# A change to a kernel

A Trainium2 kernel in raw Bass. Each change is traced through the code before it is run; then its result is given, and at the end why.

## The inputs

From the reference program:

~~~python
D_MODEL = 1024
BATCH = 1
SEQ = 1024
DEPTH = 1
PLE_DIM = 256
N_HEADS = 16
N_KV_HEADS = 2
HEAD_DIM = 64
GROUP = N_HEADS // N_KV_HEADS
ATTN_WIDTH = N_HEADS * HEAD_DIM
KV_WIDTH = N_KV_HEADS * HEAD_DIM
CONV_WIDTH = D_MODEL
CONV_KERNEL = 31
WINDOW = 128
BLOCK = 128
ROPE_DIM = HEAD_DIM // 4
ROPE_THETA = 500000.0
N_BRANCH = 2
EPS = 1e-6
MAX_POS_OFFSET = 1024
COL_SIZES = (CONV_WIDTH, CONV_WIDTH, CONV_WIDTH,
             ATTN_WIDTH, KV_WIDTH, KV_WIDTH, ATTN_WIDTH,
             D_MODEL, D_MODEL)
IN_WIDTH = sum(COL_SIZES)
kernel_name = "hybrid_conformer_conv_swa_sink_gated_merge"
_drawn_inputs = setup_inputs
def setup_inputs(seed: int = 0) -> dict:
    key = jax.random.key(seed)
    ks = jax.random.split(key, 20)
    f32 = jnp.float32
    x = jax.random.normal(ks[0], (BATCH, SEQ, D_MODEL), f32)
    p = jax.random.normal(ks[1], (DEPTH, BATCH, SEQ, PLE_DIM), f32)
    offsets = jax.random.randint(ks[2], (BATCH, 1), 0, MAX_POS_OFFSET, dtype=jnp.int32)
    positions = offsets + jnp.arange(SEQ, dtype=jnp.int32)[None, :]
    w_in = jax.random.normal(ks[3], (DEPTH, D_MODEL, IN_WIDTH), f32) * D_MODEL ** -0.5
    ln_pre = 1.0 + 0.05 * jax.random.normal(ks[4], (DEPTH, D_MODEL), f32)
    ln_post = 1.0 + 0.05 * jax.random.normal(ks[5], (DEPTH, D_MODEL), f32)
    w_dw = jax.random.normal(ks[6], (DEPTH, CONV_KERNEL, CONV_WIDTH), f32) * CONV_KERNEL ** -0.5
    b_dw = 0.02 * jax.random.normal(ks[7], (DEPTH, CONV_WIDTH), f32)
    conv_ln_g = 1.0 + 0.05 * jax.random.normal(ks[8], (DEPTH, CONV_WIDTH), f32)
    conv_ln_b = 0.02 * jax.random.normal(ks[9], (DEPTH, CONV_WIDTH), f32)
    w_pw = jax.random.normal(ks[10], (DEPTH, CONV_WIDTH, CONV_WIDTH), f32) * CONV_WIDTH ** -0.5
    sinks = 0.5 * jax.random.normal(ks[11], (DEPTH, N_HEADS), f32)
    w_br_conv = jax.random.normal(ks[12], (DEPTH, CONV_WIDTH, D_MODEL), f32) * CONV_WIDTH ** -0.5
    w_br_attn = jax.random.normal(ks[13], (DEPTH, ATTN_WIDTH, D_MODEL), f32) * ATTN_WIDTH ** -0.5
    w_out = jax.random.normal(ks[14], (DEPTH, D_MODEL, D_MODEL), f32) * D_MODEL ** -0.5
    w_ple_gate = jax.random.normal(ks[15], (DEPTH, D_MODEL, D_MODEL), f32) * D_MODEL ** -0.5
    w_ple_proj = jax.random.normal(ks[16], (DEPTH, PLE_DIM, D_MODEL), f32) * PLE_DIM ** -0.5
    return {"x": x, "p": p, "positions": positions, "w_in": w_in, "ln_pre": ln_pre,
            "ln_post": ln_post, "w_dw": w_dw, "b_dw": b_dw, "conv_ln_g": conv_ln_g,
            "conv_ln_b": conv_ln_b, "w_pw": w_pw, "sinks": sinks, "w_br_conv": w_br_conv,
            "w_br_attn": w_br_attn, "w_out": w_out, "w_ple_gate": w_ple_gate,
            "w_ple_proj": w_ple_proj}
def setup_inputs(seed=0):
    import zlib
    import numpy as np
    out = dict(_drawn_inputs(seed))
    spreads = {}
    factors = {'conv_ln_b': 4.323, 'sinks': 8.0}
    for name, (base, spread) in spreads.items():
        noise = np.random.default_rng([zlib.crc32(name.encode()), seed]).standard_normal(out[name].shape)
        drawn = base * np.exp(spread * noise) if base else spread * noise
        out[name] = __import__('jax').numpy.asarray(drawn.astype(out[name].dtype))
    for name, factor in factors.items():
        out[name] = (out[name] * factor).astype(out[name].dtype)
    return out
~~~

## The kernel

This version passes the check below. Parts that the changes do not touch are left out, as marked.

~~~python
from contextlib import ExitStack
import concourse.bass as bass
from concourse import mybir
F32 = mybir.dt.float32
F32R = mybir.dt.float32r
I32 = mybir.dt.int32
U32 = mybir.dt.uint32
ALU = mybir.AluOpType
ACT = mybir.ActivationFunctionType
AX_X = mybir.AxisListType.X
P = 128
D = 1024
S = 1024
KT = D // P
HALF = 512
PLE_KT = 2
# ... lines 17 to 19 left out
NB = S // P
HD = 64
# ... lines 22 to 30 left out
D0 = 50
# ... lines 32 to 34 left out
H0 = 82
I0 = 98
TILES = 114
WTILES = 98
PLE_STEPS = 2
FIRST = PLE_KT * P
# ... lines 41 to 45 left out
def build(nc, dram):
    with ExitStack() as ctx:
        def sem(name):
            return ctx.enter_context(nc.semaphore(name))
        KB = 1024
        start = (nc.sbuf_base + 31) // 32 * 32
        RA, RB, RC, RD, RE = (start + 32 * KB * j for j in range(5))
        W = start + 160 * KB
        G = W + 24 * KB
        def at(name, shape, dt, offset):
            return nc.alloc_sbuf_tensor_at(name, [P] + shape, dt, offset=offset)
        h_hi = at("h_hi", [KT, S], F32R, RA)
        h_lo = at("h_lo", [KT, S], F32R, RB)
        ple_out = at("ple_out", [KT, S], F32, RB)
        conv = at("conv", [KT, S], F32, RC)
        qo = at("qo", [KT, S], F32, RD)
        p_raw = at("p_raw", [PLE_KT, S], F32, RD)
        p_hi = at("p_hi", [PLE_KT, S], F32R, RD + 8 * KB)
# ... lines 64 to 69 stand in the diff
        sin_t = at("sin_t", [S], F32, RE + 16 * KB)
        rtmp = at("rtmp", [S], F32, RE + 20 * KB)
        v_t = at("v_t", [S], F32, RE + 24 * KB)
        k_raw = at("k_raw", [S], F32, RE + 28 * KB)
        probs = [at(f"probs{g}", [HEADS // 2, P], F32, RE + KB * (24, 12)[g]) for g in range(2)]
        pt_all = at("pt_all", [2, HALF], F32, RE + 16 * KB)
        pt_prev = at("pt_prev", [2, HALF], F32, RE + 20 * KB)
        vstep = at("vstep", [NB - 1, P], F32, RE + 28 * KB)
        o_hi = at("o_hi", [KT, S], F32R, RE)
# ... lines 79 to 84 left out
        m_hi = at("m_hi", [KT, S], F32R, RB)
        m_lo = at("m_lo", [KT, S], F32R, RA)
        wout = at("wout", [KT, S], F32, RC)
        x1_hi = at("x1_hi", [KT, S], F32R, RE)
        x1_lo = at("x1_lo", [KT, S], F32R, RD)
        result = at("result", [KT, S], F32, RA)
        ple_all = at("ple_all", [KT, S], F32, RB)
        w_raw = at("w_raw", [2, KT * P], F32, W)
        w_hi = at("w_hi", [2, KT * P], F32R, W + 8 * KB)
        w_lo = at("w_lo", [2, KT * P], F32R, W + 16 * KB)
        tanh_t = at("tanh_t", [S], F32, G)
        diag = at("diag", [NB, P], F32, G)
        diag_ln = at("diag_ln", [NB, P], F32, G + 4 * KB)
        x_ring = at("x_ring", [4, HALF], F32, G + 4 * KB)
        ring = at("ring", [2, S], F32, G + 4 * KB)
        work = at("work", [S], F32, G + 12 * KB)
        square = at("square", [HALF], F32, G + 14 * KB)
        sums = at("sums", [S], F32, G + 16 * KB)
        ident = at("ident", [P], F32, G + 20 * KB)
        ones = at("ones", [P], F32, G + 20 * KB + 512)
# ... lines 105 to 116 left out
        psg = ctx.enter_context(nc.psum_tensor("psg", [P, 2, S], F32))
        psb = ctx.enter_context(nc.psum_tensor("psb", [P, 4, HALF], F32))
        consts_loaded = sem("consts_loaded")
        masks_loaded = sem("masks_loaded")
        w_first_loaded = sem("w_first_loaded")
        w_first_hi = sem("w_first_hi")
# ... lines 123 to 129 stand in the diff
        w_lo_ready = sem("w_lo_ready")
        tile_done = sem("tile_done")
        ps_free = [sem("ps_free0"), sem("ps_free1")]
        spilled = [sem("spilled0"), sem("spilled1")]
        ple_spilled = [sem(f"ple_spilled{k}") for k in range(KT)]
        gate_loaded = [sem("gate_loaded0"), sem("gate_loaded1")]
        tanh_ready = sem("tanh_ready")
# ... lines 137 to 141 left out
        p_hi_ready = sem("p_hi_ready")
        p_lo_ready = sem("p_lo_ready")
        ang_ready = sem("ang_ready")
        sin_ready = sem("sin_ready")
        sq_ready = sem("sq_ready")
        sq_used = sem("sq_used")
# ... lines 148 to 152 left out
        bcast_done = sem("bcast_done")
        full_ready = sem("full_ready")
# ... lines 155 to 186 left out
        XT, PT, WALL, COLS, CONST, POS, SINKS, OUT = (dram[n] for n in (
            "xT", "pT", "weights", "cols", "masks", "positions", "sinks_b", "outT"))
        GATES, PLE = dram["gates"], dram["ple"]
        banks01 = psb[:, 0:2, :].rearrange("p b s -> p (b s)")
# ... lines 191 to 195 left out
        def col(name, k):
            return cols[:, k + COL[name]:k + COL[name] + 1]
        class Chain:
# ... lines 199 to 204 left out
                self.eng.wait_ge(self.s, self.base + self.n)
            def enter(self, i, per, first=0):
                self.before, self.per = self.base + self.n, per
                self.base, self.n = (i - first) * per + self.before, 0
            def leave(self, times):
# ... lines 210 to 216 stand in the diff
            return (2 * m, 2 * m + 1) if m < KT // 2 else ()
        def norm_beside(m):
            return ((0,), (1, 2), (3,), (4, 5), (6,), (7,), (), ())[m]
        block = ctx.enter_context(nc.Block())
        @block.sync
        def _(sp):
            def load_weights(step, slot, need=None):
# ... lines 224 to 245 stand in the diff
                with sp.Fori(0, KT // 2) as i:
                    for j in range(2):
                        load_weights(i * 2 + (tiles + PLE_STEPS + j), j, i * 2 + (first + j + 1))
            def store(h, m):
                sp.wait_ge(out_ready[h], m + 1)
                sp.dma_start(OUT[:, m, h * HALF:(h + 1) * HALF],
                             result[:, m, h * HALF:(h + 1) * HALF]).then_inc(stored, 16)
# ... lines 253 to 256 left out
            sp.wait_ge(stored, 16 * 2 * KT)
        @block.tensor
        def _(pe):
            def product(slot, rhs_hi, rhs_lo, ready=None, kts=KT, wslot=0, wk=0, halves=(0, 1), beside=None):
                for k in range(kts):
                    if beside is not None:
                        beside(k)
                    if ready is not None:
                        pe.wait_ge(lo_ready, ready + k + 1)
                    passes = ((w_hi, rhs_hi), (w_lo, rhs_hi), (w_hi, rhs_lo))
                    for n, (w, r) in enumerate(passes):
                        for h in halves:
                            mm = nc.tensor.matmul(psg[:, slot, h * HALF:(h + 1) * HALF],
# ... lines 270 to 273 left out
            def first_pair():
                order = [(0, 0)] + [(slot, k - slot) for k in range(1, KT - 2) for slot in range(2)]
                order += [(0, KT - 2), (0, KT - 1)] + [(1, k) for k in range(KT - 3, KT)]
                for slot, k in order:
# ... lines 278 to 282 left out
                    for n, (w, r) in enumerate(((w_hi, h_hi), (w_lo, h_hi), (w_hi, h_lo))):
                        for h in range(2):
                            mm = nc.tensor.matmul(psg[:, slot, h * HALF:(h + 1) * HALF], w[:, slot, k * P:(k + 1) * P],
                                                  r[:, k, h * HALF:(h + 1) * HALF],
                                                  start=(k == 0 and n == 0), stop=(k == KT - 1 and n == 2))
                    if k == KT - 1:
                        mm.then_inc(tile_done, 1)
            def tile(a2, j, rhs_hi, rhs_lo, ready=None, halves=(0, 1), beside=None):
                pe.wait_ge(w_lo_ready, a2 * 2 + (j + PLE_STEPS + 1))
                pe.wait_ge(ps_free[j], a2 + 4)
                product(j, rhs_hi, rhs_lo, ready, wslot=j, halves=halves, beside=beside)
# ... lines 294 to 297 left out
            def late_pair(first, rhs_hi, rhs_lo, ready, half):
                cols_h = slice(half * HALF, (half + 1) * HALF)
                order = [(0, k) for k in range(KT - 1)] + [(1, 0), (1, 1), (1, 2), (0, KT - 1)]
                order += [(1, k) for k in range(3, KT)]
                for slot, k in order:
                    if k == 0:
                        pe.wait_ge(w_lo_ready, first + slot + PLE_STEPS + 1)
                        pe.wait_ge(ps_free[slot], first // 2 + 4)
                    if slot == 0:
                        pe.wait_ge(lo_ready, ready + k + 1)
                    for n, (w, r) in enumerate(((w_hi, rhs_hi), (w_lo, rhs_hi), (w_hi, rhs_lo))):
                        mm = nc.tensor.matmul(psg[:, slot, cols_h], w[:, slot, k * P:(k + 1) * P], r[:, k, cols_h],
# ... lines 310 to 323 stand in the diff
                pe.wait_ge(ready, count)
                for c in blocks:
# ... lines 326 to 356 stand in the diff
            ple_tile(1)
            ple_tile(2)
            pe.wait_ge(ps_free[0], 1)
            ple_tile(3)
# ... lines 361 to 372 stand in the diff
            def turn_values(k):
                if k != 1:
                    return
                pe.wait_ge(ps_free[1], 4 + V_TILE // 2 + 1)
                for c in range(NB):
                    mm = nc.tensor.transpose(psb[:, 2 + c // 4, (c % 4) * P:(c % 4 + 1) * P], v_t[:, c * P:(c + 1) * P], ident[:])
                mm.then_inc(v_turned, 1)
            tile(Q0 // 2, 0, h_hi, h_lo)
            tile(Q0 // 2, 1, h_hi, h_lo, beside=turn_values)
            pairs(Q0 + 2, C0, h_hi, h_lo)
            def scores(p, jp):
# ... lines 384 to 392 left out
                for j2 in range(2):
                    for par in range(2):
                        rows = slice(par * HD, par * HD + HD)
                        lo = P if n == 0 else 0
                        mm = nc.tensor.matmul(psb[:, 2 * jp + par, j2 * 2 * P + lo:(j2 + 1) * 2 * P],
# ... lines 398 to 400 left out
            def turn(p, jp):
# ... lines 402 to 408 left out
                for h in range(4):
                    mm = nc.tensor.transpose(turn_bank[:, h * P:(h + 1) * P], probs[g][:, 4 * jp + h, :], ident[:])
                mm.then_inc(turned, 1)
            def outputs(p, jp):
# ... lines 413 to 421 left out
                for par in range(2):
                    mm = nc.tensor.matmul(out_bank[par * HD:(par + 1) * HD, jp * 2 * P:(jp + 1) * 2 * P], vkeys[:, n, gs],
# ... lines 424 to 430 left out
            def attention(p):
                n, h = divmod(p, 2)
                t = C0 + n
                half = slice(h * HALF, (h + 1) * HALF)
# ... lines 435 to 447 left out
                for k in range(KT):
                    if k in (1, 4) and p > 0:
                        turn(p - 1, k // 4)
                    for m, (w, r) in enumerate(((w_hi, h_hi), (w_lo, h_hi), (w_hi, h_lo))):
                        mm = nc.tensor.matmul(psg[:, 0, half], w[:, t % 2, k * P:(k + 1) * P], r[:, k, half],
                                              start=(k == 0 and m == 0), stop=(k == KT - 1 and m == 2))
                mm.then_inc((half_done, tile_done)[h], 1)
# ... lines 455 to 462 left out
            def conv_mean(k):
# ... lines 464 to 466 left out
                for h in range(2):
                    mm = nc.tensor.matmul(psb[:, h, :], ones[:], sums[:, h * HALF:(h + 1) * HALF], start=True, stop=True)
                mm.then_inc(mean_done, 1)
            outputs(2 * NB - 2, 0)
            outputs(2 * NB - 2, 1)
            pe.wait_ge(half_free, NB)
            pe.wait_ge(ps_free[1], D0 // 2 + 4)
            tile(D0 // 2, 0, h_hi, h_lo, beside=attention_end)
            pe.wait_ge(o_ready, 2 * NB)
# ... lines 476 to 491 stand in the diff
        def _(pool):
            own = Chain(pool, pool_own)
            nc.gpsimd.memset(ones[:], 1.0).then_inc(init_done, 1)
            own.step(nc.gpsimd.memset(expo[:], -0.5))
            pool.wait_ge(init_done, 1)
            own.wait()
            own.step(nc.gpsimd.tensor_tensor(rstd[:], ones[:, 0:NB], expo[:], ALU.pow))
            def rsqrt(n, c=slice(0, NB)):
# ... lines 500 to 506 stand in the diff
            own.wait()
            nc.gpsimd.tensor_scalar(cos_t[:], cos_t[:], -2.0, 1.0, ALU.mult, ALU.add).then_inc(trig_ready, 1)
# ... lines 509 to 517 stand in the diff
                act.nop(nofuse=True)
            def high(a2, j):
                act.wait_ge(w_loaded[j % 2], (a2 + j // 2) * 16 + 32)
                act.wait_ge(tile_done, a2 * 2 + (j + KT - 1))
                nc.scalar.activation(w_hi[:, j % 2, :], w_raw[:, j % 2, :], ACT.Copy).then_inc(w_hi_ready, 1)
            def product_done(a2, j):
                act.wait_ge(tile_done, a2 * 2 + (j + KT + 1))
            def read_out(a2, j):
                act.wait_ge(ps_free[j], a2 + 5)
            def split_high(dst, k, src, scale=1.0):
                settled()
# ... lines 529 to 590 stand in the diff
                product_done(a2, 0)
                act.wait_ge(ps_free[1], i * 2 + 3)
                nc.scalar.activation(tanh_t[:], psg[:, 0, :], ACT.Tanh, scale=0.5).then_inc(ps_free[0], 1)
                high(a2, 2)
                high(a2, 3)
                product_done(a2, 2)
                if not first:
                    act.wait_ge(spilled[0], i * 16)
                nc.scalar.activation(ring[:, 0, :], psg[:, 0, :], ACT.Tanh, scale=0.5).then_inc(ps_free[0], 1)
# ... lines 600 to 605 left out
                nc.scalar.activation(ring[:, 1, :], psg[:, 1, :], ACT.Tanh, scale=0.5).then_inc(ps_free[1], 1)
# ... lines 607 to 667 left out
            def gate_half(p):
                n, h = divmod(p, 2)
                half = slice(h * HALF, (h + 1) * HALF)
# ... lines 671 to 712 left out
            def square_conv(c):
# ... lines 714 to 716 left out
                nc.scalar.activation(ring[:, c % 2, :], conv[:, c, :], ACT.Square).then_inc(sq_made, 1)
            for m in range(KT):
                a2, j = (D0 + m) // 2, m % 2
                product_done(a2, j)
                act.wait_ge(full_ready, m + KT)
                nc.scalar.activation(tanh_t[:], psg[:, j, :], ACT.Tanh, scale=0.5).then_inc(tanh_ready, 1)
                high(a2, j + 2)
                act.wait_ge(full_ready, m + (KT + 1))
# ... lines 725 to 728 left out
            def load_gate(r, slot, a2):
                act.wait_ge(ps_free[slot], a2 + 4)
                act.dma_start(ring[:, slot, :], GATES[:, r, :]).then_inc(gate_loaded[slot], 16)
            def norm_tanh(k):
                act.wait_ge(ln_scaled, k + 1)
                if k >= 2:
                    act.wait_ge(ln_full, k - 1)
                nc.scalar.activation((tanh_t, work)[k % 2][:], conv[:, k, :], ACT.Tanh, bias=half_b[:, k:k + 1],
                                     scale=half_g[:, k:k + 1]).then_inc(ln_tanh, 1)
# ... lines 738 to 744 stand in the diff
                if m == 0:
                    act.wait_ge(tile_done, E0 + KT)
                for k in norm_beside(m):
                    norm_tanh(k)
# ... lines 749 to 753 left out
            with act.Fori(0, KT // 2) as i:
# ... lines 755 to 761 left out
            with act.Fori(0, KT // 2) as i:
                a2 = i + G0 // 2
                for j in range(2):
# ... lines 765 to 767 left out
                    act.wait_ge(full_ready, m + (2 * KT + 1))
# ... lines 769 to 773 left out
            def w_out_tile(a2, j, m, h):
                half = slice(h * HALF, (h + 1) * HALF)
# ... lines 776 to 781 left out
            def x1_high(h, k):
                half = slice(h * HALF, (h + 1) * HALF)
# ... lines 784 to 787 left out
            def gate_tile(a2, j, m, h, more=True):
                half = slice(h * HALF, (h + 1) * HALF)
# ... lines 790 to 800 left out
            for m in range(KT):
# ... lines 802 to 804 left out
                if m == 1:
                    for k in (0, KT // 2):
                        act.dma_start(ple_all[:, k:k + KT // 2, :], PLE[:, k:k + KT // 2, :]).then_inc(ple_loaded, 16)
# ... lines 808 to 813 left out
        def _(dve):
            own = Chain(dve, vec)
            stt = nc.vector.scalar_tensor_tensor
            def product_done(a2, j):
                dve.wait_ge(tile_done, a2 * 2 + (j + KT + 1))
            def low(step, slot):
                dve.wait_ge(w_hi_ready, step + 1)
                nc.vector.tensor_tensor(w_lo[:, slot, :], w_raw[:, slot, :], w_hi[:, slot, :].bitcast(F32),
                                        ALU.subtract).then_inc(w_lo_ready, 1)
            def tile_low(t):
                low(t + PLE_STEPS, t % 2)
            def split_low(dst, hi, k, src, count, scale=1.0):
                dve.wait_ge(hi_ready, count)
                stt(dst[:, k, :], src, scale, hi[:, k, :].bitcast(F32), ALU.mult, ALU.subtract).then_inc(lo_ready, 1)
# ... lines 828 to 877 stand in the diff
            own.step(nc.vector.tensor_scalar(cos_t[:], v_t[:], cols[:, COL_INV:COL_INV + 1], None, ALU.mult))
            own.wait()
            own.step(nc.vector.tensor_scalar(sin_t[:], cos_t[:], 0.15915494309189535, MAGIC, ALU.mult, ALU.add))
            own.wait()
            own.step(nc.vector.tensor_scalar(sin_t[:], sin_t[:], MAGIC, None, ALU.subtract))
            tile_low(2)
            for part in TWO_PI:
                own.wait()
                own.step(stt(cos_t[:], sin_t[:], -part, cos_t[:], ALU.mult, ALU.add))
            own.wait()
            nc.vector.tensor_scalar(cos_t[:], cos_t[:], 3.1415925, -3.1415925, ALU.min, ALU.max).then_inc(ang_ready, 1)
            dve.wait_ge(tile_done, KT)
            nc.vector.memset(u[0][:, 0:PAD], 0.0)
            nc.vector.memset(u[1][:, 0:PAD], 0.0).then_inc(conv_done, 1)
            def conv_input(i):
# ... lines 893 to 896 left out
                stt(u[i % 2][:, PAD:], tanh_t[:], 1.0, psg[:, 1, :], ALU.add, ALU.mult).then_inc(ps_free[1], 1)
            def add_to_mean(i):
                dve.wait_ge(conv_done, i + 2)
                dve.wait_ge(csum_done, i + 1)
                nc.vector.tensor_tensor(sums[:], sums[:], conv[:, i, :], ALU.add).then_inc(csum_done, 1)
            def conv_steps():
                for i in range(KT):
                    def tap(j):
                        return cols[:, COL_TAPS + i * TAPS + j:COL_TAPS + i * TAPS + j + 1]
                    acc, src = conv[:, i, :], u[i % 2]
# ... lines 907 to 999 left out
            def gate_half(p):
                n, h = divmod(p, 2)
                half = slice(h * HALF, (h + 1) * HALF)
# ... lines 1003 to 1013 left out
            nc.vector.tensor_tensor(vstep[:], vkeys[:, 0:NB - 1, :], vkeys[:, 1:NB, :], ALU.subtract).then_inc(vstep_ready, 1)
# ... lines 1015 to 1028 left out
            mask_turned(2 * NB - 1, 0)
            mask_turned(2 * NB - 1, 1)
            def centre(c):
                dve.wait_ge(mean_done, 1)
                stt(conv[:, c, :], banks01, -1.0 / D, conv[:, c, :], ALU.mult, ALU.add).then_inc(centred, 1)
            def add_to_variance(c):
                dve.wait_ge(sq_made, c + 1)
                dve.wait_ge(var_summed, c + 1)
                nc.vector.tensor_tensor(sums[:], sums[:], ring[:, c % 2, :], ALU.add).then_inc(var_summed, 1)
            own.wait()
# ... lines 1039 to 1046 stand in the diff
                dve.wait_ge(ps_free[j], a2 + 5)
                nc.vector.tensor_tensor(qo[:, m, :], qo[:, m, :], work[:], ALU.mult).then_inc(full_ready, 1)
                if m < KT // 2:
                    centre(2 * m)
                    centre(2 * m + 1)
                split_low(o_lo, o_hi, m, qo[:, m, :], m + (KT + 1), 0.5)
                if m < KT // 2:
# ... lines 1054 to 1060 stand in the diff
                own.step(nc.vector.tensor_scalar(conv[:, k, :], conv[:, k, :], col("ln_g", k), col("ln_b", k), ALU.mult, ALU.add))
                own.wait()
                stt(conv[:, k, :], (tanh_t, work)[k % 2][:], 1.0, conv[:, k, :], ALU.add, ALU.mult).then_inc(ln_full, 1)
            def c_low(k):
                split_low(c_lo, c_hi, k, conv[:, k, :], k + (2 * KT + 1), 0.5)
# ... lines 1066 to 1068 left out
            for m in range(KT):
# ... lines 1070 to 1080 left out
                stt(merged[:, m, :], ring[:, j, :], 1.0, psg[:, j, :], ALU.add, ALU.mult).then_inc(ps_free[j], 1)
                tile_low(E0 + m + 2)
            c_low(KT - 1)
            with dve.Fori(0, KT // 2) as i:
                for j in range(2):
# ... lines 1086 to 1088 left out
                    nc.vector.tensor_tensor(work[:], psg[:, j, :], ring[:, j, :], ALU.mult).then_inc(ps_free[j], 1)
                    low(i * 2 + (j + F0 + 2 + PLE_STEPS), j)
                    split_low(y_lo, y_hi, m, work[:], m + (3 * KT + 1), 0.5)
            with dve.Fori(0, KT // 2) as i:
                for j in range(2):
                    m = i * 2 + j
                    gate(i + G0 // 2, j, i + 9)
                    dve.wait_ge(full_ready, m + 2 * KT)
                    stt(work[:], ring[:, j, :], 1.0, psg[:, j, :], ALU.add, ALU.mult).then_inc(ps_free[j], 1)
                    dve.wait_ge(ps_free[j], i + (G0 // 2 + 5))
                    nc.vector.tensor_tensor(merged[:, m, :], merged[:, m, :], work[:], ALU.add).then_inc(full_ready, 1)
                    low(i * 2 + (j + G0 + 2 + PLE_STEPS), j)
                    split_low(m_lo, m_hi, m, merged[:, m, :], m + (4 * KT + 1), 0.5)
            own.step(nc.vector.memset(sums[:], 0.0))
            own.wait()
            def add_square(a2, j, m, h):
                half = slice(h * HALF, (h + 1) * HALF)
                dve.wait_ge(ps_free[j], a2 + 5)
                dve.wait_ge(sq_used, m + (h + 1) * KT)
# ... lines 1108 to 1114 stand in the diff
                nc.vector.tensor_tensor(wout[:, k, half], wout[:, k, half], x_ring[:, k % 4, :], ALU.add).then_inc(full_ready, 1)
            def x1_low(h, k):
                half = slice(h * HALF, (h + 1) * HALF)
                dve.wait_ge(hi_ready, (5 + h) * KT + k + 1)
                nc.vector.tensor_tensor(x1_lo[:, k, half], wout[:, k, half], x1_hi[:, k, half].bitcast(F32),
                                        ALU.subtract).then_inc(lo_ready, 1)
# ... lines 1121 to 1125 left out
            def gate_tiles(h, ms):
                half = slice(h * HALF, (h + 1) * HALF)
                for m in ms:
                    dve.wait_ge(ps_free[m % 2], (I0 + h * KT + m) // 2 + 5)
                    own.step(stt(result[:, m, half], result[:, m, half], 1.0, ple_all[:, m, half], ALU.add, ALU.mult))
                own.wait()
                for m in ms:
                    stt(result[:, m, half], result[:, m, half], 0.5, wout[:, m, half], ALU.mult, ALU.add).then_inc(out_ready[h], 1)
            with dve.Fori(0, KT // 2) as i:
                for j in range(2):
                    add_square(i + H0 // 2, j, i * 2 + j, 0)
# ... lines 1137 to 1151 stand in the diff
            for m in range(KT):
                if m < KT - 2:
                    tile_low(I0 + KT + m + 2)
                if early_gates(m):
                    gate_tiles(0, early_gates(m))
                gate_tiles(1, (m,))
SHAPES = {"xT": [P, KT, S], "pT": [P, PLE_KT, S], "weights": [P, PLE_STEPS + WTILES, KT * P], "cols": [P, NCOL],
          "masks": [P, 3, P], "positions": [P, S], "sinks_b": [P, HEADS]}
def kernel(x, p, positions, w_in, ln_pre, ln_post, w_dw, b_dw, conv_ln_g, conv_ln_b,
# ... lines 1161 to 1169 left out
    first = np.stack([glu, val, gconv, gattn], axis=2).reshape(P, 4 * KT, KT * P)
# ... lines 1171 to 1180 left out
    part, free = np.arange(P)[:, None], np.arange(P)[None, :]
# ... lines 1182 to 1192 left out
    dram = {n: nc.dram_tensor(n, SHAPES[n], mybir.dt.from_np(a.dtype), kind="ExternalInput").ap() for n, a in arrays.items()}
    dram["gates"] = nc.dram_tensor("gates", [P, 3 * KT, S], F32, kind="Internal").ap()
    dram["ple"] = nc.dram_tensor("ple", [P, KT, S], F32, kind="Internal").ap()
    dram["outT"] = nc.dram_tensor("outT", [P, KT, S], F32, kind="ExternalOutput").ap()
# ... lines 1197 to 1200 left out
~~~

## The check

Each version is built for the chip and then run in the instruction-level simulator with its race detector on. The run must end, and the outputs must be finite and agree with the reference within bounds. A version can fail by a data race, a semaphore race, a deadlock, NaN or inf, wrong values, a read of memory that it has not written, or a refusal by the build. The simulator fills memory that was never written with NaN and refuses most reads of bytes that still belong to an earlier tile. The race detector takes semaphore waits and drains, with what follows from them, as order. Queue order serves between TensorE's matmuls and transposes, except in the row-tile case below; on another engine it does not order a compute instruction's write after an earlier compute instruction's read, whatever the distance. It also counts as data races, when nothing orders them, two engines on one PSUM bank and 32-partition quadrant, reads included; two matmuls from different row tiles of one tiling mode into one bank and quadrant; and two Pool instructions in which different Q7 cores both read or both write the same 16 partitions, the cores being counted from each operand's start partition. A wait on an engine's compute instruction covers its earlier compute instructions. Most reads of SBUF or PSUM bytes last written under another tensor's name are refused, padding included.

## Change 1, to the kernel above

~~~diff
--- before.py
+++ after.py
@@ -64,6 +64,9 @@
         p_lo = at("p_lo", [PLE_KT, S], F32R, RD + 16 * KB)
         u_size = (4 * (PAD + S) + 31) // 32 * 32
         u = [at(f"u{j}", [PAD + S], F32, RD + 32 * KB - u_size * (2 - j)) for j in range(2)]
+        wp_raw = at("wp_raw", [PLE_STEPS, KT * P], F32, RE)
+        wp_hi = at("wp_hi", [PLE_STEPS, KT * P], F32R, RE + 8 * KB)
+        wp_lo = at("wp_lo", [PLE_STEPS, KT * P], F32R, RE + 16 * KB)
         kdup = at("kdup", [2, S], F32, RE)
         vkeys = at("vkeys", [NB, P], F32, RE + 8 * KB)
         cos_t = at("cos_t", [S], F32, RE + 12 * KB)
@@ -123,7 +126,7 @@
         w_first_lo = sem("w_first_lo")
         ple_free = sem("ple_free")
         pos_loaded = sem("pos_loaded")
-        p_loaded = [sem("p_loaded0"), sem("p_loaded1")]
+        p_loaded = [sem(f"p_loaded{n}") for n in range(3)]
         x_loaded = [sem(f"x_loaded{k}") for k in range(KT)]
         w_loaded = [sem("w_loaded0"), sem("w_loaded1")]
         w_hi_ready = sem("w_hi_ready")
@@ -210,7 +213,11 @@
                 assert self.n == self.per, (self.n, self.per)
                 self.base, self.n = self.before + self.per * times, 0
         def ple_slot(t):
-            return (0, 1, None, 0, 1, None, 0, 1)[t]
+            return (0, 1, None, 0, 1, None, 0, None)[t]
+        def ple_freed(t):
+            slot = ple_slot(t)
+            return ple_free if slot is None else ps_free[slot]
+        P_PARTS = ((0, slice(0, HALF)), (0, slice(HALF, S)), (1, slice(0, S)))
         def x1_beside(m):
             return ((), (0, 1), (2,), (3,), (4,), (5,), (6,), (7,))[m]
         def early_gates(m):
@@ -224,22 +231,31 @@
                 if need is not None:
                     sp.wait_ge(w_lo_ready, need)
                 sp.dma_start(w_raw[:, slot, :], WALL[:, step, :]).then_inc(w_loaded[slot], 16)
-            sp.dma_start(w_raw[:, 0, 0:FIRST], WALL[:, 0, 0:FIRST]).then_inc(w_first_loaded, 16)
-            for k in range(PLE_KT):
-                sp.dma_start(p_raw[:, k, :], PT[:, k, :]).then_inc(p_loaded[k], 16)
-            sp.dma_start(w_raw[:, 0, FIRST:], WALL[:, 0, FIRST:]).then_inc(w_loaded[0], 16)
+            sp.dma_start(wp_raw[:, 0, 0:FIRST], WALL[:, 0, 0:FIRST]).then_inc(w_first_loaded, 16)
+            sp.dma_start(wp_raw[:, 0, FIRST:], WALL[:, 0, FIRST:]).then_inc(w_loaded[0], 16)
             for k in range(4):
                 sp.dma_start(conv[:, k, :], XT[:, k, :]).then_inc(x_loaded[k], 16)
-            load_weights(1, 1)
+            sp.dma_start(wp_raw[:, 1, :], WALL[:, 1, :]).then_inc(w_loaded[1], 16)
             for k in range(4, KT):
                 sp.dma_start(conv[:, k, :], XT[:, k, :]).then_inc(x_loaded[k], 16)
             sp.dma_start(ident[:], CONST[:, 0, :]).then_inc(consts_loaded, 16)
             sp.dma_start(cols[:], COLS).then_inc(consts_loaded, 16)
+            load_weights(PLE_STEPS, 0)
+            load_weights(PLE_STEPS + 1, 1)
             sp.dma_start(upper[:], CONST[:, 1, :]).then_inc(masks_loaded, 16)
             sp.dma_start(upper_q[:], CONST[:, 2, :]).then_inc(masks_loaded, 16)
             sp.dma_start(sinks[:], SINKS).then_inc(masks_loaded, 16)
             sp.dma_start(k_raw[:].bitcast(I32), POS).then_inc(pos_loaded, 16)
-            with sp.Fori(0, H0 // 2) as i:
+            def spill_ple(t):
+                sp.wait_ge(ple_freed(t), (1, 1, 1, 2, 4, 2, 4, 3)[t])
+                sp.dma_start(PLE[:, t, :], ple_out[:, t, :]).then_inc(ple_spilled[t], 16)
+            for t in range(6):
+                spill_ple(t)
+            load_weights(PLE_STEPS + 2, 0, PLE_STEPS + 1)
+            load_weights(PLE_STEPS + 3, 1, PLE_STEPS + 2)
+            spill_ple(6)
+            spill_ple(7)
+            with sp.Fori(2, H0 // 2) as i:
                 for j in range(2):
                     load_weights(i * 2 + (PLE_STEPS + j), j, i * 2 + (j + 1))
             for first, tiles in ((H0, H0), (H0 + KT, H0), (I0, H0 + KT), (I0 + KT, H0 + KT)):
@@ -310,14 +326,14 @@
                                               start=(k == 0 and n == 0), stop=(k == KT - 1 and n == 2))
                     if k == KT - 1:
                         mm.then_inc(tile_done, 1)
-            def norm_pair(first, rhs_hi, rhs_lo, ready, half, n):
-                blocks = (range(NB // 2), range(NB // 2, NB))[n - 3]
+            def norm_pair(first, rhs_hi, rhs_lo, ready, half, h):
+                blocks = (range(NB // 2), range(NB // 2, NB))[h]
                 def sum_squares(k):
                     if k == 4:
-                        mean_square(sq_used, (n - 1) * KT, blocks)
+                        mean_square(sq_used, (h + 2) * KT, blocks)
                 def roots(k):
                     if k == 1:
-                        broadcast(n, (n - 3,))
+                        broadcast(h + 4, (h,))
                 tile(first // 2, 0, rhs_hi, rhs_lo, ready, (half,), sum_squares)
                 tile(first // 2, 1, rhs_hi, rhs_lo, None, (half,), roots)
             def mean_square(ready, count, blocks=range(NB), bank=2):
@@ -326,31 +342,34 @@
                     mm = nc.tensor.matmul(psb[:, bank, c:c + 1], sums[:, c * P:(c + 1) * P], ones[:, 0:1],
                                           start=True, stop=True)
                 mm.then_inc(msq_done, 1)
-            def broadcast(n, banks=(0, 1), source=diag):
+            def broadcast(n, banks=(0, 1), source=diag, first=0):
                 pe.wait_ge(diag_ready, n)
                 dg = source[:].rearrange("p c q -> p (c q)")
-                for h, bank in enumerate(banks):
+                for h, bank in enumerate(banks, first):
                     mm = nc.tensor.matmul(psb[:, bank, :], ones[:], dg[:, h * HALF:(h + 1) * HALF], start=True, stop=True)
                 mm.then_inc(bcast_done, 1)
+            def ple_step(t, k):
+                slot = ple_slot(t)
+                cols_k = slice(((t % 4) * PLE_KT + k) * P, ((t % 4) * PLE_KT + k + 1) * P)
+                for n, (w, r) in enumerate(((wp_hi, p_hi), (wp_lo, p_hi), (wp_hi, p_lo))):
+                    if t == 0 and n == 1 and k == 0:
+                        pe.wait_ge(w_first_lo, 1)
+                    for h in range(2):
+                        if t == 0 and n == 0:
+                            pe.wait_ge(p_hi_ready, 3 if k == 1 else h + 1)
+                        if t == 0 and n == 2:
+                            pe.wait_ge(p_lo_ready, 3 if k == 1 else h + 1)
+                        out = psb[:, 2 + h, :] if slot is None else psg[:, slot, h * HALF:(h + 1) * HALF]
+                        mm = nc.tensor.matmul(out, w[:, t // 4, cols_k], r[:, k, h * HALF:(h + 1) * HALF],
+                                              start=(k == 0 and n == 0), stop=(k == PLE_KT - 1 and n == 2))
+                if k == PLE_KT - 1:
+                    mm.then_inc(tile_done, 1)
             def ple_tile(t):
-                slot = ple_slot(t)
                 for k in range(PLE_KT):
-                    if t == 6 and k == 1:
-                        broadcast(1)
-                    cols_k = slice(((t % 4) * PLE_KT + k) * P, ((t % 4) * PLE_KT + k + 1) * P)
-                    for n, (w, r) in enumerate(((w_hi, p_hi), (w_lo, p_hi), (w_hi, p_lo))):
-                        if t == 0 and n == 0:
-                            pe.wait_ge(p_hi_ready, k + 1)
-                        if t == 0 and n == 1 and k == 0:
-                            pe.wait_ge(w_first_lo, 1)
-                        if t == 0 and n == 2:
-                            pe.wait_ge(p_lo_ready, k + 1)
-                        for h in range(2):
-                            out = psb[:, 2 + h, :] if slot is None else psg[:, slot, h * HALF:(h + 1) * HALF]
-                            mm = nc.tensor.matmul(out, w[:, t // 4, cols_k], r[:, k, h * HALF:(h + 1) * HALF],
-                                                  start=(k == 0 and n == 0), stop=(k == PLE_KT - 1 and n == 2))
-                mm.then_inc(tile_done, 1)
+                    ple_step(t, k)
             pe.wait_ge(init_done, 1)
+            for n in range(8):
+                nc.tensor.matmul(psb[:, 0, 0:P], ones[:], ones[:], start=True, stop=True)
             pe.wait_ge(w_first_hi, 1)
             ple_tile(0)
             pe.wait_ge(w_lo_ready, 1)
@@ -361,12 +380,16 @@
             pe.wait_ge(w_lo_ready, 2)
             pe.wait_ge(ps_free[1], 1)
             ple_tile(4)
-            mean_square(sq_used, KT, bank=0)
             pe.wait_ge(ple_free, 1)
             ple_tile(5)
+            mean_square(sq_used, KT, range(NB // 2), 0)
+            mean_square(sq_used, KT, range(NB // 2, NB), 1)
             pe.wait_ge(ps_free[0], 2)
-            ple_tile(6)
-            pe.wait_ge(ps_free[1], 2)
+            ple_step(6, 0)
+            broadcast(1, (0,))
+            ple_step(6, 1)
+            broadcast(2, (1,), first=1)
+            pe.wait_ge(ple_free, 2)
             ple_tile(7)
             first_pair()
             pairs(A0 + 2, Q0, h_hi, h_lo)
@@ -476,16 +499,16 @@
             tile(D0 // 2, 1, h_hi, h_lo, beside=conv_mean)
             pairs(D0 + 2, D0 + 6, h_hi, h_lo)
             tile(D0 // 2 + 3, 0, h_hi, h_lo, beside=lambda k: mean_square(var_summed, KT + 1) if k == 1 else None)
-            tile(D0 // 2 + 3, 1, h_hi, h_lo, beside=lambda k: broadcast(2, source=diag_ln) if k == 1 else None)
+            tile(D0 // 2 + 3, 1, h_hi, h_lo, beside=lambda k: broadcast(3, source=diag_ln) if k == 1 else None)
             pairs(E0, F0, o_hi, o_lo, KT)
             pairs(F0, G0, c_hi, c_lo, 2 * KT)
             pairs(G0, H0, y_hi, y_lo, 3 * KT)
             late_pair(H0, m_hi, m_lo, 4 * KT, 0)
             pairs(H0 + 2, H0 + KT, m_hi, m_lo, None, (0,))
             H1, I1 = H0 + KT, I0 + KT
-            norm_pair(H1, m_hi, m_lo, None, 1, 3)
+            norm_pair(H1, m_hi, m_lo, None, 1, 0)
             pairs(H1 + 2, I0, m_hi, m_lo, None, (1,))
-            norm_pair(I0, x1_hi, x1_lo, 5 * KT, 0, 4)
+            norm_pair(I0, x1_hi, x1_lo, 5 * KT, 0, 1)
             pairs(I0 + 2, I1, x1_hi, x1_lo, None, (0,))
             pairs(I1, TILES, x1_hi, x1_lo, 6 * KT, (1,))
         @block.gpsimd
@@ -500,7 +523,8 @@
                 pool.wait_ge(msq_ready, n)
                 own.wait()
                 nc.gpsimd.tensor_tensor(rstd[:, c], mean_sq[:, c], expo[:, c], ALU.pow).then_inc(rstd_ready, 1)
-            rsqrt(1)
+            rsqrt(1, slice(0, NB // 2))
+            rsqrt(2, slice(NB // 2, NB))
             nc.gpsimd.memset(sums[:], 0.0).then_inc(csum_done, 1)
             pool.wait_ge(sin_ready, 1)
             own.step(nc.gpsimd.tensor_tensor(cos_t[:], v_t[:], v_t[:], ALU.mult))
@@ -509,9 +533,9 @@
             nc.gpsimd.tensor_scalar(sin_t[:], sin_t[:], cols[:, COL_SGN:COL_SGN + 1], None, ALU.mult).then_inc(trig_ready, 1)
             pool.wait_ge(mean_done, 1)
             nc.gpsimd.memset(sums[:], 0.0).then_inc(var_summed, 1)
-            rsqrt(2)
-            rsqrt(3, slice(0, NB // 2))
-            rsqrt(4, slice(NB // 2, NB))
+            rsqrt(3)
+            rsqrt(4, slice(0, NB // 2))
+            rsqrt(5, slice(NB // 2, NB))
         @block.scalar
         def _(act):
             def settled():
@@ -529,62 +553,58 @@
                 nc.scalar.activation(dst[:, k, :], src, ACT.Copy, scale=scale).then_inc(hi_ready, 1)
             def spill(dst, slot):
                 act.dma_start(dst, ring[:, slot, :]).then_inc(spilled[slot], 16)
+            for n, (k, part) in enumerate(P_PARTS):
+                act.dma_start(p_raw[:, k, part], PT[:, k, part]).then_inc(p_loaded[n], 16)
             act.wait_ge(w_first_loaded, 16)
-            nc.scalar.activation(w_hi[:, 0, 0:FIRST], w_raw[:, 0, 0:FIRST], ACT.Copy).then_inc(w_first_hi, 1)
-            for k in range(PLE_KT):
-                act.wait_ge(p_loaded[k], 16)
-                nc.scalar.activation(p_hi[:, k, :], p_raw[:, k, :], ACT.Copy).then_inc(p_hi_ready, 1)
+            nc.scalar.activation(wp_hi[:, 0, 0:FIRST], wp_raw[:, 0, 0:FIRST], ACT.Copy).then_inc(w_first_hi, 1)
+            for n, (k, part) in enumerate(P_PARTS):
+                act.wait_ge(p_loaded[n], 16)
+                nc.scalar.activation(p_hi[:, k, part], p_raw[:, k, part], ACT.Copy).then_inc(p_hi_ready, 1)
             act.wait_ge(w_loaded[0], 16)
-            nc.scalar.activation(w_hi[:, 0, FIRST:], w_raw[:, 0, FIRST:], ACT.Copy).then_inc(w_hi_ready, 1)
+            nc.scalar.activation(wp_hi[:, 0, FIRST:], wp_raw[:, 0, FIRST:], ACT.Copy).then_inc(w_hi_ready, 1)
             squares = (tanh_t, work)
             def read_ple(t):
                 slot = ple_slot(t)
                 src = psb[:, 2:4, :].rearrange("p b s -> p (b s)") if slot is None else psg[:, slot, :]
-                freed = ple_free if slot is None else ps_free[slot]
                 act.wait_ge(tile_done, t + 1)
-                nc.scalar.activation(ple_out[:, t, :], src, ACT.Copy).then_inc(freed, 2 if t >= KT - 2 else 1)
-            def spill_ple(t):
-                slot = ple_slot(t)
-                freed = ple_free if slot is None else ps_free[slot]
-                act.wait_ge(freed, (1, 1, 1, 2, 2, 2, 4, 4)[t])
-                act.dma_start(PLE[:, t, :], ple_out[:, t, :]).then_inc(ple_spilled[t], 16)
+                nc.scalar.activation(ple_out[:, t, :], src, ACT.Copy).then_inc(ple_freed(t), (1, 1, 1, 1, 3, 1, 2, 1)[t])
             def square_x(k):
                 act.wait_ge(x_loaded[k], 16)
-                if k >= 2:
+                if k == 0:
+                    nc.scalar.activation(sums[:], conv[:, k, :], ACT.Square).then_inc(sq_used, 1)
+                    return
+                if k >= 3:
                     act.wait_ge(sq_used, k - 1)
                 nc.scalar.activation(squares[k % 2][:], conv[:, k, :], ACT.Square).then_inc(sq_ready, 1)
-            def first_high(j, done):
+            def first_high(j):
                 act.wait_ge(w_loaded[j], 32)
-                act.wait_ge(tile_done, done)
                 nc.scalar.activation(w_hi[:, j, :], w_raw[:, j, :], ACT.Copy).then_inc(w_hi_ready, 1)
             def h_high(k):
                 act.wait_ge(full_ready, k + 1)
                 split_high(h_hi, k, conv[:, k, :])
-            for k in range(5):
-                square_x(k)
-                if k == 3:
-                    read_ple(0)
+            square_x(0)
+            square_x(1)
+            read_ple(0)
+            square_x(2)
+            square_x(3)
+            act.wait_ge(w_loaded[1], 16)
+            nc.scalar.activation(wp_hi[:, 1, :], wp_raw[:, 1, :], ACT.Copy).then_inc(w_hi_ready, 1)
+            square_x(4)
+            read_ple(2)
             square_x(5)
-            read_ple(1)
             square_x(6)
             square_x(7)
-            read_ple(2)
-            first_high(0, 4)
             read_ple(3)
-            for t in range(4):
-                spill_ple(t)
-            for t in (4, 5):
-                read_ple(t)
-                spill_ple(t)
+            first_high(0)
+            read_ple(4)
+            first_high(1)
+            read_ple(5)
             h_high(0)
-            h_high(1)
             read_ple(6)
-            spill_ple(6)
-            h_high(2)
-            first_high(1, KT)
+            for k in range(1, 4):
+                h_high(k)
             read_ple(7)
-            spill_ple(7)
-            for k in range(3, KT):
+            for k in range(4, KT):
                 h_high(k)
             def glu_and_merge(i, first=False):
                 a2 = i * 2
@@ -738,7 +758,7 @@
             def c_high(k):
                 act.wait_ge(ln_full, k + 1)
                 split_high(c_hi, k, conv[:, k, :], 0.5)
-            act.wait_ge(bcast_done, 2)
+            act.wait_ge(bcast_done, 3)
             for m in range(KT):
                 a2, j = (E0 + m) // 2, m % 2
                 load_gate(m, j, a2)
@@ -828,50 +848,52 @@
             def variance(n, c=slice(0, NB), bank=2):
                 dve.wait_ge(msq_done, n)
                 nc.vector.tensor_scalar(mean_sq[:, c], psb[:, bank, c], 1.0 / D, EPS, ALU.mult, ALU.add).then_inc(msq_ready, 1)
-            def diagonal(n, c=slice(0, NB), into=diag):
+            def diagonal(n, c=slice(0, NB), into=diag, at=0):
                 k = c.stop - c.start
                 dve.wait_ge(rstd_ready, n)
-                nc.vector.tensor_tensor(into[:, 0:k, :], ident[:].rearrange("p (a q) -> p a q", a=1).to_broadcast([P, k, P]),
+                nc.vector.tensor_tensor(into[:, at:at + k, :], ident[:].rearrange("p (a q) -> p a q", a=1).to_broadcast([P, k, P]),
                                         rstd[:, c].rearrange("p (c a) -> p c a", a=1).to_broadcast([P, k, P]),
                                         ALU.mult).then_inc(diag_ready, 1)
             dve.wait_ge(w_first_hi, 1)
-            nc.vector.tensor_tensor(w_lo[:, 0, 0:FIRST], w_raw[:, 0, 0:FIRST], w_hi[:, 0, 0:FIRST].bitcast(F32),
+            nc.vector.tensor_tensor(wp_lo[:, 0, 0:FIRST], wp_raw[:, 0, 0:FIRST], wp_hi[:, 0, 0:FIRST].bitcast(F32),
                                     ALU.subtract).then_inc(w_first_lo, 1)
-            for k in range(PLE_KT):
-                dve.wait_ge(p_hi_ready, k + 1)
-                nc.vector.tensor_tensor(p_lo[:, k, :], p_raw[:, k, :], p_hi[:, k, :].bitcast(F32), ALU.subtract).then_inc(p_lo_ready, 1)
+            for n, (k, part) in enumerate(P_PARTS):
+                dve.wait_ge(p_hi_ready, n + 1)
+                nc.vector.tensor_tensor(p_lo[:, k, part], p_raw[:, k, part], p_hi[:, k, part].bitcast(F32),
+                                        ALU.subtract).then_inc(p_lo_ready, 1)
             dve.wait_ge(w_hi_ready, 1)
-            nc.vector.tensor_tensor(w_lo[:, 0, FIRST:], w_raw[:, 0, FIRST:], w_hi[:, 0, FIRST:].bitcast(F32),
+            nc.vector.tensor_tensor(wp_lo[:, 0, FIRST:], wp_raw[:, 0, FIRST:], wp_hi[:, 0, FIRST:].bitcast(F32),
                                     ALU.subtract).then_inc(w_lo_ready, 1)
-            for k in range(KT):
-                dve.wait_ge(sq_ready, k + 1)
-                sq = (tanh_t, work)[k % 2]
-                if k == 0:
-                    nc.vector.tensor_copy(sums[:], sq[:]).then_inc(sq_used, 1)
-                else:
-                    dve.wait_ge(sq_used, k)
-                    nc.vector.tensor_tensor(sums[:], sums[:], sq[:], ALU.add).then_inc(sq_used, 1)
+            dve.wait_ge(tile_done, 2)
+            nc.vector.tensor_copy(ple_out[:, 1, :], psg[:, 1, :]).then_inc(ps_free[1], 1)
+            for k in range(1, KT):
+                dve.wait_ge(sq_ready, k)
+                dve.wait_ge(sq_used, k)
+                nc.vector.tensor_tensor(sums[:], sums[:], (tanh_t, work)[k % 2][:], ALU.add).then_inc(sq_used, 1)
                 if k == 3:
-                    dve.wait_ge(w_loaded[1], 16)
-                    nc.vector.tensor_copy(w_hi[:, 1, :], w_raw[:, 1, :]).then_inc(w_hi_ready, 1)
-                    low(1, 1)
+                    dve.wait_ge(w_hi_ready, 2)
+                    nc.vector.tensor_tensor(wp_lo[:, 1, :], wp_raw[:, 1, :], wp_hi[:, 1, :].bitcast(F32),
+                                            ALU.subtract).then_inc(w_lo_ready, 1)
+            first, second = slice(0, NB // 2), slice(NB // 2, NB)
             dve.wait_ge(consts_loaded, 16 * 2)
+            variance(1, first, 0)
+            variance(2, second, 1)
+            diagonal(1, first)
+            diagonal(2, second, at=NB // 2)
+            tile_low(0)
+            tile_low(1)
+            dve.wait_ge(bcast_done, 2)
+            for k in range(KT + 1):
+                if k < KT:
+                    stt(conv[:, k, :], conv[:, k, :], col("ln_pre", k), banks01, ALU.mult, ALU.mult).then_inc(full_ready, 1)
+                if k > 0:
+                    dve.wait_ge(ple_spilled[k - 1], 16)
+                    split_low(h_lo, h_hi, k - 1, conv[:, k - 1, :], k)
             taps = cols[:, COL_TAPS:COL_TAPS + KT * TAPS]
             own.step(nc.vector.tensor_scalar(taps, taps, 0.5, None, ALU.mult))
             own.step(nc.vector.tensor_scalar(half_g[:], cols[:, COL["ln_g"]:COL["ln_g"] + KT], 0.5, None, ALU.mult))
             own.step(nc.vector.tensor_scalar(half_b[:], cols[:, COL["ln_b"]:COL["ln_b"] + KT], 0.5, None, ALU.mult))
-            variance(1, bank=0)
-            tile_low(0)
-            diagonal(1)
-            dve.wait_ge(bcast_done, 1)
-            for k in range(KT + 1):
-                if k < KT:
-                    stt(conv[:, k, :], conv[:, k, :], col("ln_pre", k), banks01, ALU.mult, ALU.mult).then_inc(full_ready, 1)
-                if k == 3:
-                    tile_low(1)
-                if k > 0:
-                    dve.wait_ge(ple_spilled[k - 1], 16)
-                    split_low(h_lo, h_hi, k - 1, conv[:, k - 1, :], k)
+            dve.wait_ge(tile_done, KT)
             dve.wait_ge(pos_loaded, 16)
             own.step(nc.vector.tensor_copy(v_t[:], k_raw[:].bitcast(I32)))
             own.wait()
@@ -1039,8 +1061,8 @@
             for m in range(KT):
                 a2, j = (D0 + m) // 2, m % 2
                 if m == 6:
-                    variance(2)
-                    diagonal(2, into=diag_ln)
+                    variance(3)
+                    diagonal(3, into=diag_ln)
                 dve.wait_ge(tanh_ready, m + (2 * KT + 1))
                 stt(work[:], tanh_t[:], 1.0, psg[:, j, :], ALU.add, ALU.mult).then_inc(ps_free[j], 1)
                 tile_low(D0 + m + 2)
@@ -1054,7 +1076,7 @@
                     add_to_variance(2 * m)
                     add_to_variance(2 * m + 1)
             def norm_scale(k):
-                dve.wait_ge(bcast_done, 2)
+                dve.wait_ge(bcast_done, 3)
                 nc.vector.tensor_tensor(conv[:, k, :], conv[:, k, :], banks01, ALU.mult).then_inc(ln_scaled, 1)
             def norm_finish(k):
                 dve.wait_ge(ln_tanh, k + 1)
@@ -1108,7 +1130,7 @@
                 nc.vector.tensor_tensor(sums[:, half], sums[:, half], square[:], ALU.add).then_inc(sq_used, 1)
             def x1_full(h, k):
                 half = slice(h * HALF, (h + 1) * HALF)
-                dve.wait_ge(bcast_done, 3 + h)
+                dve.wait_ge(bcast_done, 4 + h)
                 own.step(stt(wout[:, k, half], wout[:, k, half], col("ln_post", k), psb[:, h, :], ALU.mult, ALU.mult))
                 own.wait()
                 dve.wait_ge(x_again[k % 4], 16 * (2 * h + k // 4 + 1))
@@ -1137,15 +1159,15 @@
                     low(i * 2 + (j + H0 + 2 + PLE_STEPS), j)
             for m in range(KT):
                 if m == 0:
-                    variance(3, slice(0, NB // 2))
-                    diagonal(3, slice(0, NB // 2))
+                    variance(4, slice(0, NB // 2))
+                    diagonal(4, slice(0, NB // 2))
                 some_x1(0, m)
                 add_square((H0 + KT + m) // 2, m % 2, m, 1)
                 tile_low(H0 + KT + m + 2)
             for m in range(KT):
                 if m == 0:
-                    variance(4, slice(NB // 2, NB))
-                    diagonal(4, slice(NB // 2, NB))
+                    variance(5, slice(NB // 2, NB))
+                    diagonal(5, slice(NB // 2, NB))
                 some_x1(1, m)
                 tile_low(I0 + m + 2)
             dve.wait_ge(ple_loaded, 32)
~~~

### Trace

1. The diff in order:
 - `wp_raw`, `wp_hi`, `wp_lo` are added at RE+0, RE+8 KB and RE+16 KB, 8 KB each.
 - `p_loaded` grows to three semaphores.
 - `ple_slot(7)` becomes None; `ple_freed` and `P_PARTS` are added.
 - Sync loads the PLE weights into `wp_raw`, loads `w_raw` slots 0 and 1 early, takes over the PLE spills, and starts its loop at 2.
 - `norm_pair` and `broadcast` are renumbered; the PLE tiles read `wp_*`; the mean square is split over banks 0 and 1; eight warm-up matmuls are added.
 - Pool's `rsqrt` calls are renumbered.
 - Scalar issues the p loads, squares `x[0]` into `sums`, and reorders its reads.
 - Vector reads PLE tile 1, splits `wp`, and moves the taps scaling and the low splits.

2. RE overlaps. `cos_t` (RE+12..16 KB) covers `wp_hi[:,1]`; `sin_t` and `rtmp` cover `wp_lo`. `v_t` and `k_raw` start at RE+24 KB, past them. Could the angle code overwrite weights still in use? The added `dve.wait_ge(tile_done, KT)` stands before the first write of `v_t` and `cos_t`. Eight PLE tiles give `tile_done` 8, and these include every TensorE read of `wp_hi` and `wp_lo`. Vector's own read of `wp_hi[:,1]` increments `w_lo_ready` to 2, which TensorE awaits before tile 4, so that is ordered too.

3. Sync's weight semaphores, first trips. `w_loaded[0]` gets +16 from `sp.dma_start(wp_raw[:, 0, FIRST:], ...)`. Later on the queue, `load_weights(PLE_STEPS, 0)` adds another +16 to it from the transfer into `w_raw[:, 0]`. Does anything hold the second back until a wait has seen the first?
 - `need` is None, so the `sp.wait_ge(w_lo_ready, need)` inside `load_weights` is skipped.
 - Between the two stand only `dma_start` calls: x blocks, the second `wp_raw`, `ident`, `cols`. There is no wait.

4. The consumers are `act.wait_ge(w_loaded[0], 16)`, before reading `wp_raw[:, 0, FIRST:]`, and `act.wait_ge(w_loaded[0], 32)` in `first_high(0)`. The 32 needs both transfers in full. The 16 can be met by part of one and part of the other. The Trainium skill's DMA page says a transfer's increment arrives as up to 16 separate engine increments, that completion is not FIFO per issuing engine, and that two transfers in flight on one semaphore can let a wait pass before the first has landed. Queue position on sync therefore does not settle it.

5. Is there an indirect order, Scalar's wait coming before the second issue? Sync's first wait in the new code is in `spill_ple(0)`, after both `load_weights` calls. So none. The removed loop `sp.Fori(0, ...)` issued step 2 with need 1: `w_lo_ready` 1 comes after `w_hi_ready` 1, which comes after Scalar's wait for 16. That order went with the removed trips. Slot 1 has the same shape: `wp_raw[:, 1]` and `load_weights(PLE_STEPS + 1, 1)` both raise `w_loaded[1]`, and `act.wait_ge(w_loaded[1], 16)` stands between their thresholds.

6. Later trips. Step 4 goes to slot 0 with need 3: `tile_low(0)` gives `w_lo_ready` 3 after `first_high(0)` has waited for 32. Step 5 has need 4. The loop at i=2 loads step 6 with need 5. The last trip, i=40, loads steps 82 and 83 with needs 81 and 82. These are ordered; the fault is confined to the first two pairs.

7. Release counts. `ps_free[0]`: tiles 0, 3, 6 add 1, 1, 2, reaching 4. `ps_free[1]`: Vector's tile 1 adds 1 and tile 4 adds 3, reaching 4. `ple_free`: tiles 2, 5, 7 reach 3. The spill thresholds (1,1,1,2,4,2,4,3) match these totals, and TensorE's waits before tiles 3, 4, 5, 6 and 7 each name the previous reader.

8. Squares. Scalar's `sums` write makes `sq_used` 1; Vector at k=1 waits `sq_ready` 1 and `sq_used` 1. `square_x(3)` reuses `work` after `sq_used` 2, which is the add of k=1. A middle one, k=5, waits for 4, the add of k=3. The last add makes 8, equal to KT, so the later constants hold. `diag` lies on `tanh_t`, last read at k=6; Vector's wait for 7 at k=7 covers that read.

9. Split mean square. Bank 0 holds columns 0..3 and bank 1 columns 4..7, and `variance` reads the same banks. `broadcast(1, (0,))` waits `diag_ready` 1, which follows the read of bank 0 through Pool; `broadcast(2, (1,), first=1)` follows the read of bank 1, with h=1 taking the second half of `diag`. Pool's memset of `sums` comes after `msq_ready` 2, hence after both sets of matmuls. The later numbers 3, 4 and 5 agree on TensorE, Pool and Vector in the printed lines.

10. Is there a cycle? Scalar's `h_high(0)` needs `full_ready` 1, so `bcast_done` 2, so `broadcast(2)`, which comes after `ple_step(6, 1)`. That step needs `ps_free[0]` 2, from `read_ple(3)`, earlier on Scalar. `read_ple(6)` is not needed before it. Sync's waits for `w_lo_ready` 3 and 4 are met before Vector waits on `bcast_done`, so `spill_ple(6)` and `spill_ple(7)` are reached. No deadlock shows.

11. p parts. `p_hi_ready` 1, 2, 3 follow the two halves of k=0 and then k=1; TensorE waits `h + 1` for k=0 and 3 for k=1, and `p_lo_ready` likewise. Each part has its own load semaphore, so steps 3 to 5 do not recur here. `ple_out` on RB is spilled before `h_lo` is written, by `dve.wait_ge(ple_spilled[k - 1], 16)`.

12. Weighing. The one fault found is the pair of unordered transfers on `w_loaded[0]`, repeated on `w_loaded[1]`. It does not depend on a lucky schedule: no order exists in the program, so different increments can meet the wait for 16. A premature read of `wp_raw` would be its consequence, but the semaphore ambiguity is met first. The forecast is a semaphore race at Scalar's wait for 16.

Verdict before the run: it fails with a semaphore race (chance of passing: 8 in 100).

### Result

The version failed with a semaphore race.

~~~text
SemaphoreRace: Activation (I-3110) waits for semaphore $118 w_loaded0 >= 16, which can be met by SP (I-119) (incremented it to 16) and also by SP (I-131) (incremented it to 32): on hardware the wait may pass after either.
~~~

## Trying a fix

Steps 3 to 5 found this fault. I-119 is likely the `wp_raw[:, 0, FIRST:]` load and I-131 `load_weights(PLE_STEPS, 0)`. A repair can order each second load after Scalar's wait, on both slots. The `need` argument does that and keeps every `w_loaded` threshold.

~~~diff
--- before.py
+++ after.py
@@ -241,6 +241,6 @@
             sp.dma_start(ident[:], CONST[:, 0, :]).then_inc(consts_loaded, 16)
             sp.dma_start(cols[:], COLS).then_inc(consts_loaded, 16)
-            load_weights(PLE_STEPS, 0)
-            load_weights(PLE_STEPS + 1, 1)
+            load_weights(PLE_STEPS, 0, 1)
+            load_weights(PLE_STEPS + 1, 1, 2)
             sp.dma_start(upper[:], CONST[:, 1, :]).then_inc(masks_loaded, 16)
             sp.dma_start(upper_q[:], CONST[:, 2, :]).then_inc(masks_loaded, 16)
~~~

`w_lo_ready` 1 and 2 follow `w_hi_ready` 1 and 2, which follow Scalar's waits for 16, so each second increment now comes after the wait. The new risk is a cycle: `w_lo_ready` 2 needs the x blocks, both `wp_raw` loads, and PLE tiles 0 and 1. Their loads are issued earlier on sync or by Scalar, so none appears. What remains is a second fault, perhaps in a left-out count. Chance of passing: 83 in 100.

The patched version passed the check.

The run confirms that the gated loads clear the reported race on slot 0, and the check finds no race on slot 1 and no deadlock; the patched version was not run on a chip. Of the x blocks, `w_lo_ready` 2 needs only the first four. The patch cures the fault but adds more order than needed. `w_raw` is a buffer apart from `wp_raw`, yet its first loads now wait for Vector's splits of the PLE weights, giving up part of the early load: needs 1 and 2 are those of the removed first trip. The masks, sinks and positions queue behind them.

## Why change 1 failed

The deciding rule is the one behind the message: an increment that could meet the wait in place of one that it counts must be ordered after the wait or after the increments that it counts. The second load's increment was ordered after neither. The Trainium skill's DMA page, named in step 4, gives the reason. A chip could thus read `wp_raw` before it has landed, so harm is possible (not run).

Before the change, the need in the loop's first trip guarded the reuse of `w_raw` and also kept the two transfers apart; the separate `wp_raw` made the early load look free.

The trace in hindsight. The forecast was right. Steps 3 to 5 decided it, and they hold: the same semaphore, `need` None, no sync wait before `spill_ple(0)`, and the order lost with the removed first trips. The patched version passed with nothing but the two needs changed, which bears the cause out. The message names slot 0 only; slot 1's fault, found in step 5, follows from the printed code and is closed by need 2.

To carry over. When a change gives a DMA its own buffer and drops the wait that guarded the old one, check whether that wait also kept two transfers on one semaphore apart; if so, split the semaphore, order the later increment after the wait or after the increments that it counts, or let the wait count both transfers.
